# A change to a kernel

A Trainium2 kernel in raw Bass. Each change is traced through the code before it is run; then its result is given, and at the end why.

## The inputs

From the reference program:

~~~python
D_MODEL = 1024
BATCH = 1
SEQ = 256
DEPTH = 1
GLA_HEADS = 4
GLA_DK = 64
GLA_DV = 128
GLA_RANK = 16
GLA_TAU = 16.0
GLA_CHUNK = 64
MOBA_HEADS = 8
MOBA_HD = 64
MOBA_BLOCK = 256
MOBA_TOPK = 3
MOBA_QCHUNK = 64
ROPE_THETA = 10000.0
MIX_WIDTH = GLA_HEADS * GLA_DV + MOBA_HEADS * MOBA_HD
IN_SPLITS = (GLA_HEADS * GLA_DK, GLA_HEADS * GLA_DK, GLA_HEADS * GLA_DV, GLA_HEADS * GLA_DV,
             GLA_RANK, MOBA_HEADS * MOBA_HD, MOBA_HEADS * MOBA_HD, MOBA_HEADS * MOBA_HD)
IN_WIDTH = sum(IN_SPLITS)
PEER_HEADS = 8
PEER_NKEYS = 128
PEER_N = PEER_NKEYS * PEER_NKEYS
PEER_QDIM = 256
PEER_TOPK = 16
PEER_TOKCHUNK = 128
EPS = 1e-6
DEPTH_2 = 2
PLE_DIM = 256
BLOCK = 128
SB_HEADS = 8
SB_DIM = 64
SB_WIDTH = SB_HEADS * SB_DIM
HG_HEADS = 4
HG_DK = 128
HG_DV = 128
HG_QK = HG_HEADS * HG_DK
HG_V = HG_HEADS * HG_DV
HG_CHUNK = 64
AB_SPLITS = [SB_WIDTH] * 3 + [HG_QK] * 2 + [HG_V] * 2
AB_IN = sum(AB_SPLITS)
AB_OUT = SB_WIDTH + HG_V
SW_HEADS = 16
SW_KV_HEADS = 4
def setup_inputs(seed=0):
    out = dict(first_inputs(seed))
    for name, value in second_inputs(seed + 1).items():
        if name != "x":
            out[name + "_2"] = value
    return out
def setup_inputs(seed=0):
    import zlib
    import numpy as np
    out = dict(_drawn_inputs(seed))
    spreads = {}
    factors = {'gla_b_alpha': 2.838,
     'gla_out_norm_w': 4.944,
     'moba_q_norm_w': 8.0,
     'moba_k_norm_w': 8.0,
     'mix_scale': 5.554,
     'norm2_w': 25.589,
     'mix_norm_2': 3.925,
     'hg_out_norm_2': 7.07,
     'q_norm_2': 8.0,
     'k_norm_2': 8.0,
     'sinks_2': 64.0,
     'ffn_norm_2': 3.456,
     'ffn_conv_b_2': 3.612,
     'ple_norm_2': 64.0,
     'rel_bias_2': 4.992}
    for name, (base, spread) in spreads.items():
        noise = np.random.default_rng([zlib.crc32(name.encode()), seed]).standard_normal(out[name].shape)
        drawn = base * np.exp(spread * noise) if base else spread * noise
        out[name] = __import__('jax').numpy.asarray(drawn.astype(out[name].dtype))
    for name, factor in factors.items():
        out[name] = (out[name] * factor).astype(out[name].dtype)
    return out
~~~

## The kernel

This version passes the check below. Parts that the changes do not touch are left out, as marked.

~~~python
from contextlib import ExitStack
import numpy as np
import concourse.bass as bass
from concourse import mybir
F32 = mybir.dt.float32
F32R = mybir.dt.float32r
U32 = mybir.dt.uint32
ALU = mybir.AluOpType
ACT = mybir.ActivationFunctionType
AX = mybir.AxisListType.X
P = 128
D = 1024
S = 256
TT = S // P
# ... lines 15 to 17 left out
GH, GDK, GDV, GRANK, CH = 4, 64, 128, 16, 64
HD = 64
PH, NKEYS, TOPK = 8, 128, 16
UNITS = TT * PH
SWH, SWKV, WIN, NBUCK = 16, 4, 128, 32
DFF = 2816
FT = DFF // P
LEVELS = [1, 2, 4, 8, 16, 32]
BANK = 512
PLAN = [("vecs", 1), ("norm0_0", 2), ("norm0_1", 2), ("win", 2), ("gr", 1), ("conv", 1), ("relb", 1),
# ... lines 28 to 35 left out
        ("ab_4", 2), ("ab_5", 1), ("sb_C", 6), ("ab_5b", 1), ("ab_6", 1), ("hg_B", 2), ("hg_T", 4), ("ab_6b", 1), ("hg_suf", 2),
        ("sb_O", 2), ("hg_D", 2), ("hg_R3", 2), ("hg_L0", 2), ("hg_L1", 2), ("hg_R4", 2), ("hg_L2", 2), ("hg_U", 3), ("hg_L3", 2),
        ("hg_R5", 2), ("hg_L4", 2), ("hg_L5", 2),
        ("hg_O", 2),
# ... lines 40 to 48 stand in the diff
         ("proj1_0", 2), ("gate1", 2), ("proj1_1", 2)]
J, N = {}, {}
_at = 0
for _name, _n in PLAN:
    J[_name], N[_name] = _at, _n
    _at += _n
END = {k: J[k] + N[k] for k in J}
def tile_job(name, n, t):
    if name == "win":
        if n in (1, 5):
            return (J[f"win_{n}"], J[f"win_{n}b"])[t]
        return t + (J["win"] if n == 0 else J["win_2"] if n == 2 else J["win_3"] + 2 * (n - 3))
    if name in ("wout", "about", "cout"):
        return J[name + "_last"] if n == t == 1 else J[name] + 2 * t + n
    if name == "ab":
        return J[f"ab_{n}b"] if t and f"ab_{n}b" in J else J[f"ab_{n}"] + t
    if name.startswith("gate"):
        return (J[name + "_first"], J[name + "_mid"], J[name], J[name] + 1)[2 * t + n]
    if n == 2:
        return J["c_2b"] if t else J["c_2"]
    return J[name + "_first"] if n == t == 0 else J[name] + 2 * n + t - 1
# ... lines 70 to 73 left out
def shape_constants():
# ... lines 75 to 77 left out
    cols, at = [], {}
# ... lines 79 to 117 left out
def build(nc, a, out, at):
    ctx = ExitStack()
    with ctx:
        sems = {}
        def sem(name):
            if name not in sems:
                sems[name] = ctx.enter_context(nc.semaphore(name))
            return sems[name]
        def sb(name, shape, dt=F32):
            return ctx.enter_context(nc.sbuf_tensor(name, shape, dt))
        SLOT, HALF = 4096, 2048
        O_RAW, O_HI, O_LO, O_SCR, O_XN, O_X, O_T, O_PROJ, O_A, O_B, O_END = np.cumsum(
# ... lines 130 to 138 left out
        SCR = place("scratch", [P, 4096], O_SCR)
        XN = place("x_norm", [P, TT, D], O_XN)
        X = place("x_res", [P, TT, D], O_X)
# ... lines 142 to 147 left out
        PROJ = place("proj", [P, 7168], O_PROJ)
# ... lines 149 to 153 left out
        A = place("work_a", [P, 4096], O_A)
        B = place("work_b", [P, 4096], O_B)
        PHI = place("ple_hi", [P, 2, S], O_B + 1024, F32R)
        PLO = place("ple_lo", [P, 2, S], O_B + 1536, F32R)
        C = sb("consts", [P, sum(n for _, n in at.values())])
        VEC = sb("vec_cols", [P, 72])
        CONV = sb("conv_cols", [P, 2, 4 * 2 * FT])
        GAIN = sb("gain_rows", [P, 2 * GDV + 4 * HD])
        ALB = sb("alpha_bias", [P, GH * GDK])
# ... lines 163 to 168 stand in the diff
            return C[:, o:o + n]
        ident, cum, suf, incl, ones = (const(n) for n in ("ident", "cum", "suf", "incl", "ones"))
        causal_add = const("causal_add")
# ... lines 172 to 175 left out
        def root_col(t):
            return SS[:, 2 + t:3 + t]
        PAIRS = (0, 1, 2, 3)
        MIX_PAIRS = {0: PAIRS, 1: PAIRS, 2: PAIRS}
        LB_GAIN, HG_GAIN = GAIN[:, 0:GDV], GAIN[:, GDV:2 * GDV]
        QK_GAIN = [GAIN[:, 2 * GDV + n * HD:2 * GDV + (n + 1) * HD] for n in range(4)]
        proj_in = PROJ[:, 0:6144].rearrange("p (t n) -> p t n", t=TT)
        proj_ab = PROJ[:, 0:7168].rearrange("p (t n) -> p t n", t=TT)
        proj_c = PROJ[:, 0:3072].rearrange("p (t n) -> p t n", t=TT)
        BIAS = PROJ[:, 3072:7168].rearrange("p (h s) -> p h s", h=SWH)
        KDUP = A[:, 3072:4096].rearrange("p (t h d n) -> p t h d n", t=TT, h=SWKV, d=2)
        KT = B[:, 0:1024].rearrange("p (v t) -> p v t", v=4)
        QT = SCR[:, 2048:4096].rearrange("p (v t) -> p v t", v=8)
        PB = [A[:, 0:2048], SCR[:, 0:2048]]
        PT = A[:, 2048:4096].rearrange("p (b t) -> p b t", t=P)
# ... lines 191 to 196 stand in the diff
            return cols.rearrange("p (b t) -> p b t", t=P)
        M0, M1, M2 = (ROWS[:, n * SLOT:(n + 1) * SLOT] for n in (1, 3, 5))
        ST = M1[:, 0:1536].rearrange("p (c h v) -> p c h v", c=3, h=4)
        KSC = M1[:, 1536:3072].rearrange("p (c n) -> p c n", c=3)
        LEV = SCR[:, 3328:4096].rearrange("p (l t) -> p l t", l=6)
# ... lines 202 to 285 left out
        pe_done, evac_done = sem("pe_done"), sem("evac_done")
# ... lines 287 to 300 left out
        C_ORDER = [2, 0, 1]
        RING = 4
        UP_BODIES = FT // RING
        def halves(n):
            return (2 * n, 2 * n + 1)
# ... lines 306 to 334 left out
        for name, n, h, src in PIECES:
# ... lines 336 to 371 left out
        def split_lo(eng, name, n):
            w = pieces[name, n]
            eng.wait_ge(raw_loaded[w.r], w.landed)
# ... lines 375 to 383 stand in the diff
        def _(sp):
            def free(name, n):
                b = pieces[name, n].raw_before
# ... lines 387 to 389 left out
            def load(name, n):
                w = pieces[name, n]
                free(name, n)
                sp.dma_start(part(w.raw, w.src.shape[1]), w.src).then_inc(raw_loaded[w.r], 16)
# ... lines 394 to 412 left out
            for dst, src in ((LB_GAIN, a["gla_out_norm_w"]), (HG_GAIN, a["hg_out_norm_2"]), (QK_GAIN[0], a["moba_q_norm_w"]),
                             (QK_GAIN[1], a["moba_k_norm_w"]), (QK_GAIN[2], a["q_norm_2"]), (QK_GAIN[3], a["k_norm_2"]),
                             (ALB[:, :], a["gla_b_alpha"]), (SINK[:, :], a["sinks_2"])):
                sp.dma_start(dst, src[0].partition_broadcast(P)).then_inc(sem("gain_loaded"), 16)
            sp.dma_start(SCR[:, 3328:4096], a["c_levels"][:, 0:6 * P]).then_inc(sem("levels_loaded"), 16)
# ... lines 418 to 423 left out
            sp.dma_start(bias_scratch.rearrange("h (t u) -> h t u", u=PER),
                         BROW[:, 0:PER].unsqueeze(1).broadcast_to([SWH, P, PER])).then_inc(sem("bias_written"), 16)
# ... lines 426 to 446 left out
            sp.dma_start(SCR[:, 2048:2048 + 3 * P], a["c_levels"][:, 6 * P:9 * P]).then_inc(sem("spans_loaded"), 16)
# ... lines 448 to 453 left out
            def ffn_loads(l):
                def load_up(h, col):
                    src = up_w[l].rearrange("(c p) (g n) -> p c g n", p=P, g=2)
                    dst = RAW[:, h * HALF:(h + 1) * HALF].rearrange("p (c g n) -> p c g n", c=KC, g=2)
                    for g in range(2):
                        sp.dma_start(dst[:, :, g, :], src[:, :, g, bass.ds(col, P)]).then_inc(raw_loaded[h], 16)
# ... lines 460 to 500 left out
            def split(name, n, first=0):
                w = pieces[name, n]
                pool.wait_ge(raw_loaded[w.r], w.landed)
                pool.wait_ge(hi_ready[w.h], w.count)
                for c0 in range(first, HALF, BANK):
                    c = slice(c0, c0 + BANK)
                    ins = pool.tensor_tensor(w.lo[:, c], w.raw[:, c], w.hi[:, c].bitcast(F32), ALU.subtract)
                ins.then_inc(lo_ready[w.h], 1)
# ... lines 509 to 629 left out
                    pool.wait_ge(sem("att_max"), TT + 1)
# ... lines 631 to 633 left out
                    pool.wait_ge(sem("att_max"), TT + 3)
                    split("cout", 2)
        @block.scalar
        def _(act):
# ... lines 638 to 643 left out
            def root(dst, src, n):
                root_no[0] += 1
                act.wait_ge(sem("sumsq_ready"), root_no[0])
                nc.scalar.activation(dst, src, ACT.Sqrt, bias=eps_col, scale=1.0 / n).then_inc(rstd, 1)
            def x_hi(j, col=None, pairs=PAIRS, jobs=(0, 1, 2, 3)):
                for n in jobs:
                    m = pairs[n]
                    act.wait_ge(pe_done, j + n + 1)
                    if col is None:
                        ins = act.copy(XHI[:, 2 * m:2 * m + 2, :], PS[:, (j + n) % 8, :].rearrange("p (c t) -> p c t", c=2))
                    for c in range(0 if col is None else 2):
                        f = 2 * m + c
                        ins = nc.scalar.activation(XHI[:, f, :], PS[:, (j + n) % 8, c * S:(c + 1) * S], ACT.Copy,
                                                   scale=VEC[:, col + f:col + f + 1])
                    ins.then_inc(sem("x_hi_ready"), 1)
            def sqrt_table():
                nc.scalar.activation(SS[:, 94:95], eps_col, ACT.Sqrt)
            norm_no, roots = [0, 0], {}
            def norm_root(k, t, first, second):
# ... lines 663 to 665 left out
                act.wait_ge(*first)
# ... lines 667 to 672 left out
                nc.scalar.activation(SS[:, 100 + t:101 + t], SS[:, 96 + 2 * t:97 + 2 * t], ACT.Identity, bias=eps_col,
                                     scale=1.0 / D).then_inc(sem("half_mean"), 1)
                act.wait_ge(sem("squares"), 2 * root_of)
                act.wait_ge(sem("half_mean"), root_of)
                nc.scalar.activation(SS[:, 2 + t:3 + t], SS[:, 97 + 2 * t:98 + 2 * t], ACT.Sqrt, bias=SS[:, 100 + t:101 + t],
                                     scale=1.0 / D).then_inc(sem("norm_root"), 1)
# ... lines 679 to 681 left out
                act.wait_ge(sem("norm_rstd"), root_of)
                for m in range(2):
                    cols = slice(m * BANK, (m + 1) * BANK)
                    nc.scalar.activation(xn[:, t, cols], X[:, t, cols], ACT.Copy, scale=SS[:, 2 + t:3 + t]).then_inc(xn_ready[t], 1)
            def added(job):
                return (evac_done, job + 1)
            def norm_hi(k, t, parts=(0, 1)):
                for half in parts:
                    j = J[f"norm{k}_{t}"] + half
                    act.wait_ge(pe_done, j + 1)
                    for c in range(4):
                        f = 4 * half + c
                        col = NORM_COL[k] + f
                        ins = nc.scalar.activation(XHI[:, f, t * P:(t + 1) * P], PS[:, j % 8, c * P:(c + 1) * P], ACT.Copy,
                                                   scale=VEC[:, col:col + 1])
                    ins.then_inc(sem("norm_hi_ready"), 1)
            def split(name, n):
                split_hi(act, act.copy, name, n)
# ... lines 700 to 716 left out
            act.copy(W_GR_HI[:, :], SCR[:, 2048:2048 + KC * GRANK]).then_inc(sem("gr_hi_ready"), 1)
# ... lines 718 to 731 left out
            nc.scalar.activation(gB_, gB_, ACT.Exp, scale=-1.0).then_inc(sem("g_exp"), 1)
# ... lines 733 to 736 left out
            for p in halves(5):
                split("win", p)
            act.wait_ge(evac_done, tile_job("win", 4, 1) + 1)
            nc.scalar.activation(proj_in[:, :, 1024:1536], proj_in[:, :, 1024:1536], ACT.Silu).then_inc(sem("silu_gate"), 1)
            att_no = [0]
            def exp_unit(t, sink=None):
                u, cols = att_no[0], (t + 1) * P
                att_no[0] += 1
                neg_max = ATT(u)[:, 8:16]
                act.wait_ge(sem("att_max"), u + 1)
                for h in range(8):
                    w = PB[u % 2][:, h * cols:(h + 1) * cols]
                    ins = nc.scalar.activation(w, w, ACT.Exp, bias=neg_max[:, h:h + 1], scale=-1.0)
                    if h % 4 == 3:
                        ins.then_inc(sem("att_exp"), 1)
                if sink:
                    act.wait_ge(sem("sink_ready"), u - TT + 1)
                    nc.scalar.activation(ATT(u)[:, 0:8], ATT(u)[:, 0:8], ACT.Exp).then_inc(sem("sink_exp"), 1)
            def weights_out(j, t, u=None):
                for m in range(2 * (t + 1)):
                    act.wait_ge(pe_done, j + m + 1)
                    act.wait_ge(evac_done, j + m)
                    dst = PT[:, 4 * m:4 * m + 4, :] if u is None else window_weights(u, 4 * m, 4)
                    act.copy(dst, PS[:, (j + m) % 8, :].rearrange("p (b t) -> p b t", b=4)).then_inc(evac_done, 1)
# ... lines 761 to 766 left out
            def mixed(k, second):
# ... lines 768 to 770 left out
                for t in range(TT):
                    act.wait_ge(pe_done, j + t + 1)
                    nc.scalar.activation(SQ[:, t], PS[:, (j + t) % 8, :], ACT.Square).then_inc(sem("head_squares"), 1)
# ... lines 774 to 794 left out
            for m in range(3):
                j = J["subk_rest"] + m
                act.wait_ge(pe_done, j + 1)
                act.copy(SKT[:, 4 * m + 4:4 * m + 8, :], PS[:, j % 8, :].rearrange("p (b t) -> p b t", b=4)).then_inc(evac_done, 1)
            act.wait_ge(sem("head_done"), 2)
            act.copy(HEAD[:, 1], PS[:, J["query_0"] % 8, 0:2 * P]).then_inc(sem("head_copied"), 1)
            def query_cols(m):
# ... lines 802 to 804 left out
                if m == 0:
                    d, src = qT[:, 0, :, P:S], PS[:, j % 8, 2 * P:4 * P]
                else:
                    d, src = qT[:, m % 2], PS[:, j % 8, :]
                act.copy(d, src.rearrange("p (c t) -> p c t", c=2)).then_inc(evac_done, 1)
            def score_cols(m):
# ... lines 811 to 814 left out
                act.copy(SCORE_HEADS[:, t0:TT, 2 * m * P:2 * (m + 1) * P],
                         PS[:, j % 8, 2 * P * t0:].rearrange("p (t n) -> p t n", n=2 * P)).then_inc(evac_done, 1)
# ... lines 817 to 819 left out
            def weights(u, q, b):
# ... lines 821 to 825 left out
                for k in range(4):
                    ins = nc.scalar.activation(r_wt[:, b % 2, k:k + 1], r_act[:, b % 2, k:k + 1], ACT.Copy,
                                               scale=r_gate[:, q, 4 * b + k:4 * b + k + 1])
                ins.then_inc(sem("weights_ready"), 1)
            def diag(u, b, wait=True):
                act.wait_ge(sem("weights_ready"), u * 4 + (b + 1))
                if wait:
# ... lines 833 to 917 left out
            for n, L in enumerate(LEVELS[:3]):
# ... lines 919 to 921 left out
                nc.scalar.activation(e[:, :, 0:L], e[:, :, 0:L], ACT.Exp, scale=-1.0).then_inc(sem("h_relexp"), 1)
            act.wait_ge(evac_done, END["hg_suf"])
            nc.scalar.activation(hSF, hSF, ACT.Exp).then_inc(sem("h_sufexp"), 1)
            for n in range(3, 6):
                for m in range(2):
# ... lines 927 to 929 left out
                    nc.scalar.activation(hE[n][:, m * BANK:(m + 1) * BANK], PS[:, j % 8, :], ACT.Exp).then_inc(evac_done, 1)
# ... lines 931 to 935 left out
            def act_ffn(l, k, name):
                j0 = J[f"up{l}"]
                residual_norm(k, name, [(f"up{l}", 0), (f"up{l}", 1)])
                def up_copy(n):
                    p, t = n % 2, n // 2
                    act.wait_ge(sem("up_tokens_done"), 4 * l + n + 1)
                    act.copy(UP_TOKENS[:, (2 * p + t) * S:(2 * p + t + 1) * S],
                             PS[:, (j0 + 2 + 4 * t + p) % 8, 0:S]).then_inc(sem("up_copied"), 1)
# ... lines 944 to 949 left out
                def step(i, tiles, more):
                    def silu(q):
                        act.wait_ge(evac_done, i * 2 * RING + (j0 + 2 * q + 2))
                        nc.scalar.activation(CT[:, q, 0:S], CT[:, q, 0:S], ACT.Silu).then_inc(sem("silu_done"), 1)
                    for q in range(tiles):
                        if more is None or i:
                            act.wait_ge(sem("hidden_ready"), i * RING + (FT * l + q + 1 - RING))
                        act.wait_ge(pe_done, i * 2 * RING + (j0 + 2 * q + 2))
                        summed = more is None or i or q >= 2
                        if summed:
                            for o, b in up_parts(j0, q):
                                ins = act.copy(o, b[:, :, S:2 * S])
                            ins.then_inc(sem("low_copied"), 1)
                        if more is None:
                            w = pieces[f"up{l}", q]
                            act.wait_ge(raw_loaded[w.h], i * 32 + (w.landed + 32))
                            act.copy(w.hi[:, :], w.raw[:, :]).then_inc(hi_ready[w.h], 1)
                        else:
                            split(*more[q])
                        if summed:
                            act.wait_ge(sem("up_summed"), i * RING + ((FT - 2) * l + q - 1))
                        for g in range(2):
                            ins = nc.scalar.activation(CT[:, q, g * S:(g + 1) * S], PS[:, (j0 + 2 * q + g) % 8, 0:S], ACT.Identity,
                                                       bias=CONV[:, l, bass.ds(i * RING + (3 * 2 * FT + g * FT + q), 1)],
                                                       scale=CONV[:, l, bass.ds(i * RING + (2 * 2 * FT + g * FT + q), 1)])
                        ins.then_inc(sem("tap2_done"), 1)
                        if q:
                            silu(q - 1)
                    silu(tiles - 1)
# ... lines 979 to 986 left out
            def gate_sigmoid(l, n, t):
# ... lines 988 to 990 left out
                act.wait_ge(sem("norm_rstd"), roots[4 + 3 * l, t])
                nc.scalar.activation(GATE[:, t, n * BANK:(n + 1) * BANK], PS[:, j % 8, :], ACT.Sigmoid,
                                     scale=root_col(t)).then_inc(evac_done, 1)
            def act_ple(l, k):
# ... lines 995 to 1014 left out
                if l == 0:
                    norm_hi(5, 0)
                    split("c", 2)
                    sqrt_table()
                    norm_hi(5, 1)
                    norm_root(5, 1, (sem("ple_added"), 3), (sem("ple_added"), 4))
# ... lines 1021 to 1031 stand in the diff
                    act.wait_ge(evac_done, j + m)
                    act.copy(dst[:, 2 * m:2 * m + 2, :],
                             PS[:, (j + m) % 8, :].rearrange("p (c t) -> p c t", c=2)).then_inc(evac_done, 1)
            def window_key_pairs(j):
                for m in range(2):
                    act.wait_ge(pe_done, j + m + 1)
# ... lines 1038 to 1064 stand in the diff
            act_ple(1, 7)
        @block.vector
        def _(v):
            own, counts = [0], {}
            def step(ins, s=None, wait=True):
                s = s or "dve_chain"
                counts[s] = counts.get(s, 0) + 1
                ins.then_inc(sem(s), 1)
                if wait:
                    v.wait_ge(sem(s), counts[s])
            def bank(j):
                v.wait_ge(pe_done, j + 1)
                return PS[:, j % 8, :]
            def freed(ins, j, wait=False):
                ins.then_inc(evac_done, 1)
                if wait:
                    v.wait_ge(evac_done, j + 1)
            def bc(ap, n, axis=2):
                x = ap.unsqueeze(axis)
                shape = list(x.shape)
                shape[axis] = n
                return x.broadcast_to(shape)
# ... lines 1087 to 1091 left out
            def transposed(j, n, dst, col=None):
                for m in range(n):
                    src = bank(j + m)[:, :].rearrange("p (c t) -> p c t", c=2)
# ... lines 1095 to 1100 left out
            def key_pairs(j, n, dst):
                for m in range(n):
                    src = bank(j + m).rearrange("p (c t) -> p c t", c=2)
# ... lines 1104 to 1109 left out
            def x_lo(j, col=None, pairs=PAIRS):
                v.wait_ge(evac_done, j)
                for n, m in enumerate(pairs):
                    src = bank(j + n)
                    hi_no[0] += 1
                    v.wait_ge(sem("x_hi_ready"), hi_no[0])
                    if col is None:
                        ins = nc.vector.tensor_tensor(XLO[:, 2 * m:2 * m + 2, :], src.rearrange("p (c t) -> p c t", c=2),
                                                      XHI[:, 2 * m:2 * m + 2, :].bitcast(F32), ALU.subtract)
                    for c in range(0 if col is None else 2):
                        f = 2 * m + c
                        ins = nc.vector.scalar_tensor_tensor(out=XLO[:, f, :], in0=src[:, c * S:(c + 1) * S],
                                                             scalar=VEC[:, col + f:col + f + 1],
                                                             in1=XHI[:, f, :].bitcast(F32), op0=ALU.mult, op1=ALU.subtract)
                    freed(ins, j + n)
                v.wait_ge(evac_done, j + len(pairs))
            rstd_no, norm_hi_no = [0], [0]
            def norm_rstd(t):
                rstd_no[0] += 1
                v.wait_ge(sem("norm_root"), rstd_no[0])
                nc.vector.reciprocal(SS[:, 2 + t:3 + t], SS[:, 2 + t:3 + t]).then_inc(sem("norm_rstd"), 1)
            def norm_lo(k, t, parts=(0, 1)):
                v.wait_ge(evac_done, J[f"norm{k}_{t}"])
                for half in parts:
                    j = J[f"norm{k}_{t}"] + half
                    src = bank(j)
# ... lines 1136 to 1176 left out
            freed(nc.vector.tensor_copy(VEC[:, :], bank(J["vecs"])[:, 0:72]), J["vecs"], wait=True)
# ... lines 1178 to 1186 left out
            v.wait_ge(sem("norm_rstd"), rstd_no[0])
# ... lines 1188 to 1191 left out
            def early_tables():
# ... lines 1193 to 1196 left out
                freed(nc.vector.tensor_tensor(BROW, bank(J["relb"])[0:SWH, 0:384], OUTSIDE, ALU.add), J["relb"], wait=True)
# ... lines 1198 to 1200 left out
            def head_norms(view, n, ss, rs, gain, rope=None, ready=None, waiting=None, between=None):
                sq = A[:, 0:TT * n * HD].rearrange("p (t h n) -> p t h n", t=TT, n=HD)
# ... lines 1203 to 1209 left out
                for t in range(TT):
# ... lines 1211 to 1220 left out
                    step(nc.vector.tensor_tensor(x1c, x1, cos1, ALU.mult), wait=False)
                    step(nc.vector.tensor_tensor(x2s, x2, sin2, ALU.mult), wait=False)
                    step(nc.vector.tensor_tensor(x2c, x2, cos2, ALU.mult), wait=False)
                    step(nc.vector.tensor_tensor(x1s, x1, sin1, ALU.mult))
                    step(nc.vector.tensor_tensor(x1, x1c, x2s, ALU.subtract), wait=False)
# ... lines 1226 to 1233 left out
            def gla_gate():
                g2, src = (x.rearrange("p (t n) -> p t n", t=TT) for x in (gG, bank(J["alpha"])))
# ... lines 1236 to 1238 left out
                freed(ins, J["alpha"], wait=True)
# ... lines 1240 to 1244 left out
            def gla_sums():
                freed(nc.vector.tensor_copy(gB_, bank(J["gla_cum"])), J["gla_cum"])
                freed(nc.vector.tensor_copy(gS, bank(J["gla_cum"] + 1)), J["gla_cum"] + 1)
                freed(nc.vector.tensor_copy(gDECR, bank(J["gla_dec"])[:, 0:8]), J["gla_dec"], wait=True)
# ... lines 1249 to 1254 left out
            def head_norm(k, first_job, gates, dst):
                for t in range(TT):
                    j, ss, rs = first_job + t, SS[:, 8 + 4 * t:12 + 4 * t], SS[:, 16 + 4 * t:20 + 4 * t]
                    v.wait_ge(sem("head_squares"), TT * k + t + 1)
                    step(nc.vector.tensor_reduce(ss, SQ[:, t].rearrange("p (h n) -> p h n", n=GDV), AX, ALU.add), "sumsq_ready")
                    freed(nc.vector.tensor_tensor(OUTN[:, t], bank(j), gates[:, t], ALU.mult), j, True)
                    reciprocal_root(rs, rs)
                    o4, d4 = (x.rearrange("p (h n) -> p h n", n=GDV) for x in (OUTN[:, t], dst[:, t]))
                    step(nc.vector.tensor_tensor(d4, o4, bc(rs, GDV), ALU.mult), "mixed", t == 1)
            att_no = [0]
            def logits(j, t, add, sink=None, behind=None):
                u, cols = att_no[0], (t + 1) * P
                att_no[0] += 1
                per = BANK // cols
                st = ATT(u)
                v.wait_ge(evac_done, j)
                heads = PB[u % 2][:, 0:8 * cols].rearrange("p (h s) -> p h s", h=8)
                for m in range(8 // per):
                    src = bank(j + m).rearrange("p (h s) -> p h s", h=per)
                    d = heads[:, alternate(per, m), :]
                    freed(nc.vector.scalar_tensor_tensor(out=d, in0=src, scalar=-HD ** -0.5, in1=add(alternate(per, m), per, cols),
                                                         op0=ALU.mult, op1=ALU.subtract), j + m, m == 8 // per - 1)
                if behind:
                    behind()
                if sink is None:
                    step(nc.vector.tensor_reduce(st[:, 8:16], heads, AX, ALU.min), "att_max")
                else:
                    step(nc.vector.tensor_reduce(st[:, 8:16], heads, AX, ALU.min))
                    step(nc.vector.tensor_tensor(st[:, 8:16], st[:, 8:16], NEG_SINK[:, sink], ALU.min), "att_max")
                    step(nc.vector.tensor_tensor(st[:, 0:8], SINK[:, sink], st[:, 8:16], ALU.add), "sink_ready")
            def attended(u, jo, t, dst, sinks=None):
                nk = t + 1
                st = ATT(u)
                den = st[:, 16:24]
                v.wait_ge(sem("att_exp"), 2 * u + 2)
                view = PB[u % 2][:, 0:8 * nk * P].rearrange("p (h s) -> p h s", h=8)
                if jo is None:
                    step(nc.vector.tensor_reduce(den, view, AX, ALU.add))
                    if sinks is not None:
                        v.wait_ge(sem("sink_exp"), sinks)
                        step(nc.vector.tensor_tensor(den, den, st[:, 0:8], ALU.add))
                    step(nc.vector.reciprocal(den, den))
                    return
                v.wait_ge(evac_done, jo)
                src = bank(jo).rearrange("p (h n) -> p h n", h=8)
                freed(nc.vector.tensor_tensor(dst.rearrange("p (h n) -> p h n", h=8), src, bc(den, HD), ALU.mult), jo, True)
            def causal(heads, n, cols):
                return bc(causal_add[:, 2 * P - cols:2 * P], n, 1)
# ... lines 1303 to 1320 left out
            def moba_keys():
                gla_sums()
                moba_qk(1, waiting=gla_scaled, between=last_splits)
# ... lines 1324 to 1356 left out
            first = PS[:, J["score_first"] % 8, :]
            v.wait_ge(sem("head_done"), 1)
            nc.vector.tensor_copy(HEAD[:, 0], first[:, 0:2 * P]).then_inc(sem("head_copied"), 1)
            v.wait_ge(sem("head_turned"), 1)
            nc.vector.tensor_copy(qT[:, 0, :, 0:P], first[:, 2 * P:4 * P].rearrange("p (c t) -> p c t", c=2)).then_inc(sem("head_ready"), 1)
# ... lines 1362 to 1364 left out
            freed(nc.vector.tensor_copy(SCORE[:, 0:2 * P], bank(j)[:, 0:2 * P]), j, wait=True)
            ROUTE_COUNT = [1, 3, 7, 9, 12, 13, 15, 16, 18, 20, 21, 22, 23]
            def route_stage(n, u, q, early=False):
# ... lines 1368 to 1386 left out
                elif n == 4:
# ... lines 1388 to 1390 left out
                    nc.vector.tensor_tensor(cand, bc(r_sv[:, 0], TOPK), bc(r_sv[:, 1], TOPK, 1),
                                            ALU.add).then_inc(sem("route_step"), 1)
# ... lines 1393 to 1434 left out
            def tokens_to_psum(t):
                tokens, gain = (x.rearrange("p (m n) -> p m n", m=2) for x in (XN[:, t], N2W))
# ... lines 1437 to 1518 left out
            v.wait_ge(sem("norm_rstd"), rstd_no[0])
# ... lines 1520 to 1550 left out
            def sb_logits():
                at_add = at["before_add"][0]
                for m in range(6):
                    j = J["sb_Z"] + m
                    heads, cols = (2, S) if m < 4 else (4, P)
                    add = bc(C[:, at_add:at_add + cols], heads, 1)
                    src = bank(j).rearrange("p (h t) -> p h t", h=heads)
# ... lines 1558 to 1618 left out
            v.sem_inc(sem("state_ready"))
# ... lines 1620 to 1666 left out
            def ple_add(l, t):
                for m in range(2):
# ... lines 1669 to 1672 left out
                    nc.vector.tensor_tensor(d, d, g, ALU.add).then_inc(sem("ple_added"), 1)
            def vec_ple(l, k):
# ... lines 1675 to 1682 left out
                src = bank(j).rearrange("p (c t) -> p c t", c=2)
# ... lines 1684 to 1688 left out
                if l == 0:
                    norm_rstd(0)
# ... lines 1691 to 1693 left out
                if l == 0:
                    norm_lo(5, 1)
                    norm_rstd(1)
# ... lines 1697 to 1739 stand in the diff
                t, g = u % 2, u // 2
                def biased(heads, n, cols):
                    return BIAS[:, 8 * g + heads.start:8 * g + heads.stop:2, 2 * P - cols:2 * P]
                logits(J[f"sw_L{u}"], t, biased, sink=slice(8 * g, 8 * g + 8))
            def window_sums(u):
                attended(first + u, None, u % 2, None, sinks=u + 1)
# ... lines 1746 to 1768 stand in the diff
        def _(pe):
            def bank(j):
                if j >= 8:
                    pe.wait_ge(evac_done, j - 7)
                return PS[:, j % 8, :]
            def spin(j, n, cols=S):
                b = bank(j)
                for _ in range(n):
                    pe.matmul(b[:, 0:cols], ident, C[:, 0:cols], start=True, stop=True)
            def transposes(j, blocks):
                b = bank(j)
                for n, src in enumerate(blocks):
                    ins = pe.transpose(b[:, n * P:(n + 1) * P], src, ident)
                ins.then_inc(pe_done, 1)
# ... lines 1783 to 1820 left out
            def dense_tile(name, n, t, x_ready=(None, None), between=None, parts=(0, 1), low_half=None):
                j = tile_job(name, n, t)
                b = bank(j) if 0 in parts else PS[:, j % 8, :]
                for half in parts:
                    if half and between:
                        between()
                    if x_ready[half] is not None:
                        pe.wait_ge(evac_done, x_ready[half])
                    hi, lo = split_weights(name, 2 * n + half, 4)
                    for c in range(4):
                        if low_half and c == 2:
                            pe.wait_ge(low_half, half + 1)
                        f = 4 * half + c
                        ins = product(b, xs(f, slice(t * P, (t + 1) * P)), (hi[:, c, :], lo[:, c, :]), f == 0, f == KC - 1)
                if 1 in parts:
                    ins.then_inc(pe_done, 1)
# ... lines 1837 to 1867 left out
            pe.transpose(PS[:, J["vecs"], 0:72], VROW[0:72, :], ident[0:72, 0:72]).then_inc(pe_done, 1 + 2 * TT)
            spin(J["win"], 14, P)
            for t in range(TT):
                dense_tile("win", 0, t, normed(0, t), low_half=sem("win_low_half"))
# ... lines 1872 to 1931 left out
            def logits(j, t, pair, variant, queries=QT):
                cols = (t + 1) * P
                per = BANK // cols
                for m in range(0, 8 // per, 2):
                    two = [bank(j + m), bank(j + m + 1)]
                    for n in range(2 * per):
                        hh, rows = m * per + n, slice(n % 2 * HD, (n % 2 + 1) * HD)
                        ins = pe.matmul(two[n % 2][:, n // 2 * cols:(n // 2 + 1) * cols], queries[rows, pair(hh), t * P:(t + 1) * P],
                                        KT[rows, variant(hh), 0:cols], start=True, stop=True)
                        if n // 2 == per - 1:
                            ins.then_inc(pe_done, 1)
            def attention_T(u, jp, t):
                for m in range(2 * (t + 1)):
                    pe.wait_ge(sem("att_exp"), 2 * u + 1 + m // (t + 1))
                    transposes(jp + m, [PB[u % 2][:, (4 * m + n) * P:(4 * m + n + 1) * P] for n in range(4)])
            def attended(jp, jo, t, values, weight=lambda b: PT[:, b, :]):
                nk = t + 1
                b = bank(jo)
                for h in range(8):
                    if h * nk % 4 == 0:
                        pe.wait_ge(evac_done, jp + h * nk // 4 + 1)
                    for k in range(nk):
                        ins = pe.matmul(b[:, h * HD:(h + 1) * HD], weight(h * nk + k), values(k, h),
                                        start=(k == 0), stop=(k == nk - 1))
# ... lines 1956 to 2202 left out
            def ffn(l, k, ple):
# ... lines 2204 to 2230 left out
                def down_tile(n, t):
# ... lines 2232 to 2235 left out
                    for r in range(2):
                        c = 2 * n + r
                        for m in range(2):
                            cols = slice(m * BANK, (m + 1) * BANK)
# ... lines 2240 to 2254 left out
            def ple(l, k):
# ... lines 2256 to 2260 left out
                def proj(t):
# ... lines 2262 to 2264 left out
                    for m in range(2):
                        cols = slice(m * BANK, (m + 1) * BANK)
# ... lines 2267 to 2278 left out
            dense_tile("c", 0, 0, normed(5, 0), lambda: norm_T(5, 1))
            dense_tile("c", 0, 1, normed(5, 1))
            dense_chunk("c", 1)
# ... lines 2282 to 2294 stand in the diff
            def window_out(u):
                g = u // 2
                attended(J[f"sw_P{u}"], J[f"sw_O{u}"], u % 2,
                         lambda k, h: proj_c[:, k, 1280 + ((8 * g + h) // 4) * HD:1280 + ((8 * g + h) // 4 + 1) * HD],
                         lambda b: window_weights(u, b)[:, 0, :])
            def window_mixed(g, j):
                pe.wait_ge(evac_done, END[f"sw_O{2 * g + 1}"])
# ... lines 2302 to 2324 stand in the diff
                           lambda: window_mixed(1, J["mix2b"]), lambda: up_tokens(1, 1, 0))
            ffn(1, 6, 7)
            ple(1, 7)
# ... lines 2328 to 2349 left out
~~~

## The check

Each version is built for the chip and then run in the instruction-level simulator with its race detector on. The run must end, and the outputs must be finite and agree with the reference within bounds. A version can fail by a data race, a semaphore race, a deadlock, NaN or inf, wrong values, a read of memory that it has not written, or a refusal by the build. The simulator fills memory that was never written with NaN and refuses most reads of bytes that still belong to an earlier tile.

## Change 1, to the kernel above

~~~diff
--- before.py
+++ after.py
@@ -40,9 +40,9 @@
         ("mix1", 4), ("about", 3), ("norm3_0", 2), ("about_last", 1), ("norm3_1", 2), ("up0", 2 * FT),
         ("down0_0", 2), ("norm4_0", 2), ("down0_1", 2), ("pT0", 1), ("gate0_first", 1), ("norm4_1", 2), ("gate0_mid", 1),
         ("proj0_0", 2), ("gate0", 2), ("norm5_0", 2), ("proj0_1", 2),
-        ("norm5_1", 2), ("c_first", 1), ("c", 3), ("sw_K", 2), ("c_2", 1), ("sw_Q0", 2), ("c_2b", 1),
-        ("sw_L0", 2), ("sw_L1", 4), ("sw_P0", 2), ("sw_O0", 1), ("sw_Q1", 2), ("sw_P1", 4), ("sw_L2", 2), ("sw_L3", 4),
-        ("sw_P2", 2), ("sw_O1", 1), ("sw_P3", 4), ("sw_O2", 1), ("mix2", 2), ("sw_O3", 1), ("mix2b", 2)]
+        ("norm5_1", 2), ("c_first", 1), ("c", 3), ("sw_K", 2), ("sw_Q0", 2), ("c_2", 1), ("c_2b", 1),
+        ("sw_L0", 2), ("sw_L1", 4), ("sw_Q1", 2), ("sw_L2", 2), ("sw_P0", 2), ("sw_O0", 1), ("sw_L3", 4), ("sw_P1", 4),
+        ("sw_P2", 2), ("sw_O1", 1), ("sw_O2", 1), ("sw_P3", 4), ("mix2", 2), ("sw_O3", 1), ("mix2b", 2)]
 SW_UNITS = 4
 PLAN += [("cout", 3), ("norm6_0", 2), ("cout_last", 1), ("norm6_1", 2), ("up1", 2 * FT),
          ("down1_0", 2), ("norm7_0", 2), ("down1_1", 2), ("pT1", 1), ("gate1_first", 1), ("norm7_1", 2), ("gate1_mid", 1),
@@ -163,6 +163,7 @@
         SINK = sb("sink_rows", [P, SWH])
         NEG_SINK = sb("neg_sink_rows", [P, SWH])
         SS = sb("stats", [P, 120])
+        LATE_STATS = sb("late_stats", [P, 48])
         PS = ctx.enter_context(nc.psum_tensor("ps", [P, 8, BANK], F32))
         def const(name):
             o, n = at[name]
@@ -191,6 +192,8 @@
         def alternate(per, m):
             first = 2 * per * (m // 2) + m % 2
             return slice(first, first + 2 * per - 1, 2)
+        WINDOW_SQUARES = [[A[:, 0:256], A[:, 256:512]], [A[:, 512:1024], A[:, 1024:1536]], [B[:, 1024:1536], B[:, 1536:2048]]]
+        QK_PRODUCT = QK_GAIN[3]
         def window_weights(u, b, n=1):
             o = b % 8 * P
             cols = proj_c[:, b // 8, o:o + n * P] if u % 2 else A[:, 2048 + o:2048 + o + n * P]
@@ -375,9 +378,11 @@
             eng.wait_ge(hi_ready[w.h], w.count)
             eng.tensor_tensor(w.lo[:, :], w.raw[:, :], w.hi[:, :].bitcast(F32), ALU.subtract).then_inc(lo_ready[w.h], 1)
         def window_stats(block, t):
-            ss, rs, n = ((8, 56, 8), (104, 72, 8), (40, 48, 4))[block]
+            ss, rs, n = ((40, 48, 4), (8, 56, 8), (104, 72, 8))[block]
             return SS[:, ss + n * t:ss + n * (t + 1)], SS[:, rs + n * t:rs + n * (t + 1)]
         def ATT(u):
+            if u >= 4:
+                return LATE_STATS[:, 24 * (u % 2):24 + 24 * (u % 2)]
             return SS[:, 8 + 24 * (u % 2):32 + 24 * (u % 2)]
         block = ctx.enter_context(nc.Block())
         @block.sync
@@ -1021,11 +1026,14 @@
                     split("c", 3)
             act_ffn(0, 3, "about")
             act_ple(0, 4)
-            def window_roots(block):
-                for t in range(TT):
-                    root(*window_stats(block, t)[::-1], HD)
-            def window_root(block, t):
-                root(*window_stats(block, t)[::-1], HD)
+            def window_square(n, t):
+                j = tile_job("c", n, t)
+                act.wait_ge(pe_done, j + 1)
+                act.wait_ge(sem("norm_rstd"), roots[5, t])
+                nc.scalar.activation(WINDOW_SQUARES[n][t], PS[:, j % 8, 0:BANK if n else 256], ACT.Square,
+                                     scale=root_col(t)).then_inc(sem("window_squares"), 1)
+            def window_root(n, t):
+                root(*window_stats(n, t)[::-1], HD)
             def window_columns(j, n, dst):
                 for m in range(n):
                     act.wait_ge(pe_done, j + m + 1)
@@ -1038,27 +1046,32 @@
                     act.wait_ge(evac_done, j + m)
                     act.copy(KT[:, 2 * m:2 * m + 2, :], PS[:, (j + m) % 8, :].rearrange("p (c t) -> p c t", c=2)).then_inc(evac_done, 1)
             for t in range(TT):
-                window_root(2, t)
+                window_square(0, t)
+                window_root(0, t)
             for p in range(4, 6):
                 split("c", p)
             for t in range(TT):
-                window_root(0, t)
+                window_square(1, t)
+                window_root(1, t)
             window_key_pairs(J["sw_K"])
             window_columns(J["sw_Q0"], 2, QT[:, 0:4])
-            window_root(1, 0)
-            for p in halves(0):
-                split("cout", p)
-            window_root(1, 1)
+            window_square(2, 0)
+            window_root(2, 0)
+            split("cout", 0)
+            window_square(2, 1)
+            window_root(2, 1)
+            split("cout", 1)
+            window_columns(J["sw_Q1"], 2, QT[:, 4:8])
             exp_unit(0, sink=True)
             weights_out(J["sw_P0"], 0, 0)
             exp_unit(1, sink=True)
-            window_columns(J["sw_Q1"], 2, QT[:, 4:8])
+            exp_unit(0, sink=True)
             weights_out(J["sw_P1"], 1, 1)
+            weights_out(J["sw_P2"], 0, 2)
+            exp_unit(1, sink=True)
+            weights_out(J["sw_P3"], 1, 3)
+            x_hi(J["mix2"], jobs=(0, 1))
             split("cout", 2)
-            for u in range(2, SW_UNITS):
-                exp_unit(u % 2, sink=True)
-                weights_out(J[f"sw_P{u}"], u % 2, u)
-            x_hi(J["mix2"], jobs=(0, 1))
             split("cout", 3)
             x_hi(J["mix2b"] - 2, jobs=(2, 3))
             act_ffn(1, 6, "cout")
@@ -1697,43 +1710,38 @@
                     v.wait_ge(sem("norm_rstd"), rstd_no[0])
             vec_ffn(0, 3, "about")
             vec_ple(0, 4)
-            def window_norm(block, t, ready=None, between=None):
-                n = SWKV if block == 2 else 8
-                x = proj_c[:, t, 512 * block:512 * block + n * HD].rearrange("p (h n) -> p h n", n=HD)
-                sq = A[:, 0:n * HD].rearrange("p (h n) -> p h n", n=HD)
-                ss, rs = window_stats(block, t)
-                step(nc.vector.tensor_tensor(sq, x, x, ALU.mult))
-                step(nc.vector.tensor_reduce(ss, sq, AX, ALU.add), "sumsq_ready")
-                if between:
-                    between()
+            sq_no = [0]
+            def window_norm(n, t):
+                j = tile_job("c", n, t)
+                heads = 8 if n else SWKV
+                ss, rs = window_stats(n, t)
+                sq_no[0] += 1
+                v.wait_ge(sem("window_squares"), sq_no[0])
+                step(nc.vector.tensor_reduce(ss, WINDOW_SQUARES[n][t].rearrange("p (h n) -> p h n", n=HD), AX, ALU.add), "sumsq_ready")
+                src = bank(j)
+                if n == 0:
+                    step(nc.vector.tensor_scalar(proj_c[:, t, 1280:1536], src[:, 256:512], root_col(t), None, ALU.mult), wait=False)
                 reciprocal_root(rs, rs)
-                step(nc.vector.tensor_tensor(x, x, bc(rs, HD), ALU.mult))
-                step(nc.vector.tensor_tensor(x, x, bc(QK_GAIN[3 if block == 2 else 2], n, 1), ALU.mult), ready)
-                return x
-            def window_columns(m, t):
-                j = tile_job("c", m, t)
-                c = C_ORDER[m]
-                freed(nc.vector.tensor_scalar(proj_c[:, t, c * BANK:(c + 1) * BANK], bank(j), root_col(t), None, ALU.mult), j, wait=True)
-            def window_keys(t):
-                keys = window_norm(2, t)
-                step(nc.vector.tensor_copy(KDUP[:, t], bc(keys, 2)), "keys_ready")
+                first = 512 * (n - 1) if n else 1024
+                d3, s3 = (x.rearrange("p (h n) -> p h n", n=HD) for x in (proj_c[:, t, first:first + heads * HD], src[:, 0:heads * HD]))
+                v.wait_ge(evac_done, j)
+                freed(nc.vector.scalar_tensor_tensor(out=d3, in0=s3, scalar=root_col(t), in1=bc(rs, HD), op0=ALU.mult, op1=ALU.mult), j, True)
+                if n == 0:
+                    gain = QK_PRODUCT.unsqueeze(1).unsqueeze(1).broadcast_to([P, SWKV, 2, HD])
+                    step(nc.vector.tensor_tensor(KDUP[:, t], bc(d3, 2), gain, ALU.mult), "keys_ready")
+                else:
+                    v.sem_inc(sem("queries_ready"))
             v.wait_ge(sem("gain_loaded"), 16 * 8)
             step(nc.vector.tensor_scalar(NEG_SINK[:, :], SINK[:, :], -1.0, None, ALU.mult))
-            window_columns(0, 0)
+            step(nc.vector.tensor_tensor(QK_PRODUCT, QK_GAIN[2], QK_GAIN[3], ALU.mult))
+            window_norm(0, 0)
             split_lo(v, "c", 3)
-            window_keys(0)
-            window_columns(0, 1)
-            window_keys(1)
+            window_norm(0, 1)
             for p in halves(2):
                 split_lo(v, "c", p)
-            for t in range(TT):
-                window_columns(1, t)
-                window_norm(0, t, "queries_ready")
-            v.wait_ge(evac_done, J["c_2"])
-            window_columns(2, 0)
-            window_norm(1, 0, "queries_ready")
-            v.wait_ge(evac_done, J["c_2b"])
-            window_columns(2, 1)
+            for n in range(1, 3):
+                for t in range(TT):
+                    window_norm(n, t)
             v.wait_ge(sem("bias_loaded"), 16)
             first = att_no[0]
             def window_logits(u):
@@ -1746,23 +1754,23 @@
             def window_out(u):
                 t, g = u % 2, u // 2
                 attended(first + u, J[f"sw_O{u}"], t, XN[:, t, g * 512:(g + 1) * 512])
-            def first_logits():
-                for u in range(2):
-                    window_logits(u)
-            window_norm(1, 1, "queries_ready", first_logits)
+            window_logits(0)
+            window_logits(1)
             window_sums(0)
+            v.wait_ge(pe_done, END["sw_P0"])
+            window_logits(2)
             window_out(0)
+            v.wait_ge(pe_done, END["sw_P1"])
+            window_logits(3)
             window_sums(1)
-            window_logits(2)
-            window_logits(3)
             window_out(1)
             window_sums(2)
+            window_out(2)
             window_sums(3)
-            window_out(2)
             x_lo(J["mix2"], pairs=(0, 1))
             window_out(3)
+            x_lo(J["mix2b"], pairs=(2, 3))
             split_lo(v, "cout", 3)
-            x_lo(J["mix2b"], pairs=(2, 3))
             vec_ffn(1, 6, "cout")
             vec_ple(1, 7)
         @block.tensor
@@ -2282,13 +2290,12 @@
             pe.wait_ge(sem("keys_ready"), TT)
             for m in range(2):
                 transposes(J["sw_K"] + m, [KDUP[:, t, 2 * m + c].rearrange("p d n -> p (d n)") for c in range(2) for t in range(TT)])
-            dense_tile("c", 2, 0)
             def window_queries(block):
                 pe.wait_ge(sem("queries_ready"), TT * (block + 1))
                 qk_T(J[f"sw_Q{block}"], columns(proj_c, 512 * block, 4))
             def window_logits(u):
                 t, g = u % 2, u // 2
-                pe.wait_ge(evac_done, END[f"sw_Q{g}"])
+                pe.wait_ge(evac_done, max(END["sw_K"], END[f"sw_Q{g}"]))
                 logits(J[f"sw_L{u}"], t, lambda h: (8 * g + h) // 2, lambda h: (8 * g + h) // 4)
             def window_T(u):
                 attention_T(TT + u, J[f"sw_P{u}"], u % 2)
@@ -2302,23 +2309,22 @@
                 qk_T(j, columns_of_tiles(4 * g))
             def columns_of_tiles(c0):
                 return [lambda t, c=c: XN[:, t, c * P:(c + 1) * P] for c in range(c0, c0 + 4)]
-            dense_tile("c", 2, 1, between=lambda: window_queries(0))
+            dense_tile("c", 2, 0, between=lambda: window_queries(0))
+            dense_tile("c", 2, 1)
             window_logits(0)
             window_logits(1)
-            spin(J["sw_P0"], 6)
+            window_queries(1)
+            spin(J["sw_L2"], 2)
+            window_logits(2)
             window_T(0)
-            spin(J["sw_O0"], 2)
             window_out(0)
-            window_queries(1)
+            window_logits(3)
             window_T(1)
-            window_logits(2)
-            window_logits(3)
-            spin(J["sw_P2"], 7)
             window_T(2)
             window_out(1)
+            window_out(2)
             spin(J["sw_P3"], 2)
             window_T(3)
-            window_out(2)
             window_mixed(0, J["mix2"])
             window_out(3)
             residual_dense("cout", 6, (END["mix2"], END["mix2b"]), lambda: up_tokens(1, 0, 0),
~~~

### Trace

1. Hunks in order.
- PLAN: sw_Q0 now precedes c_2. Q1 and L2 precede P0, L3 precedes P1, O2 precedes P3.
- LATE_STATS [P,48] is new.
- WINDOW_SQUARES lies over A[0:1536] and B[1024:2048]; QK_PRODUCT aliases QK_GAIN[3].
- window_stats is reindexed, and `ATT(u>=4)` moves to LATE_STATS.
- ACT gains window_square, and its copies, exps and splits are reordered.
- DVE's window_norm is rewritten, and logits, sums and outs are reordered.
- PE's order changes and two spins change.

2. Job numbers relative to c_first=0: c 1-3, sw_K 4-5, Q0 6-7, c_2 8, c_2b 9, L0 10-11, L1 12-15, Q1 16-17, L2 18-19, P0 20-21, O0 22, L3 23-26, P1 27-30, P2 31-32, O1 33, O2 34, P3 35-38, mix2 39-40, O3 41, mix2b 42-43. The total stays 44. PE completes in this order: in `dense_tile("c", 2, 0, between=...)` Q0 finishes before half 1 of c_2.

3. Does window_square meet its operands? ACT waits `pe_done, j + 1` and norm_rstd, then squares 256 columns (n=0) or 512. DVE waits window_squares 1..6 before reading the bank, so the two reads of one bank are ordered. The B[1024:2048] squares overwrite PHI/PLO after c_2 is complete; PE's earlier matmuls complete in program order, so their reads are over. The root_col scale inside Square gives the squares of the scaled row, as intended.

4. Is the norm arithmetic right? Keys are x·root·rs times gain[2]·gain[3], and queries are x·root·rs. Their dot product equals the old one. `QK_PRODUCT` is written in place elementwise after gain_loaded 128, then waited on dve_chain. KDUP[:, t], bc(d3,2) and gain all have shape [P,4,2,64]. The scalar_tensor_tensor has one PSUM tensor (s3) and one SBUF tensor (rs), which is legal: a Vector instruction may take one tensor input from PSUM.

5. Can evac_done be met by the wrong increment? DVE waits `evac_done, j`, frees, and waits j+1. For job 8 it waits for 8, which needs ACT's K and Q0 copies; the Q0 copies need queries_ready 2, given after jobs 2 and 3. ACT's K copy waits 4. `v.sem_inc(sem("queries_ready"))` follows the wait for j+1, so the projected columns are written. The counts 2 and 4 match PE's waits.

6. Stats columns: block 0 uses 40-55, block 1 uses 8-23 and 56-71, block 2 uses 104-119 and 72-87. Logits write 8-55 only after all six norms. Units 4 and 5 take LATE_STATS[0:24] and [24:48], so their stats do not destroy those of units 2 and 3. LATE_STATS adds only 192 bytes per partition.

7. Does the new order deadlock? ACT copies Q1 after evac_done 16 and 17, reached by DVE's L0/L1 and its own first Q1 copy. PE's L2 waits 18. PE T0 waits att_exp 5, and its banks wait 13 and 14. DVE's wait for END P0 (22) is then met; it frees 18 and 19, ACT copies 20 and 21, and O0 frees 22. PE L3 needs at most 19, and T1's last bank needs 23. DVE's wait for END P1 (31) is met and 23-26 are freed. ACT then copies 27-32. O1 and O2 free 33 and 34 before P3's first copy waits for 35. The chain closes.

8. Are the weight buffers reused safely? Unit 2's weights go to A[2048:3072] after pe_done 32, beyond O0. Unit 3's go to proj_c after pe_done 36, beyond O1. Unit 1's overwrite the query columns after P1, beyond Q1.

9. What about the logit buffers, `PB[u % 2]`? The attention counter starts at TT=2 here (PE uses `attention_T(TT + u, ...)`), so window units 0 and 2 use PB[0], and 1 and 3 use PB[1]. For PB[0], DVE runs `window_sums(0)`, waits `pe_done, END["sw_P0"]`, then `window_logits(2)`. The sum and PE's transposes have both finished reading, so that pair is sound.

10. For PB[1] the order is `v.wait_ge(pe_done, END["sw_P1"])`, `window_logits(3)`, `window_sums(1)`. The wait protects PE's reading, but not the denominator. window_logits(3) writes 8×256=2048 columns of PB[1] for counter 5. window_sums(1) then calls attended(3, None, ...), whose view is `PB[u % 2][:, 0:8 * nk * P]`, the same 2048 columns. Its waits are `att_exp, 8` and sink_exp 2, both about unit 1's old exponentials. Those were overwritten, so den holds sums from unit 3's data instead.

11. Is that read at least ordered with ACT? exp_unit for counter 5 waits `att_max, 6`, given inside window_logits(3) before window_sums(1) begins. ACT's earlier work is weights_out P1 and P2. P1 needs pe_done 28-31 and evac_done 27-30; P2 needs pe_done 32-33 and evac_done 31-32. PE's T2 needs att_exp 9 and 10 and evac_done up to 25. None of these increments comes from DVE after window_sums(1). So ACT's in-place `nc.scalar.activation(w, w, ACT.Exp, ...)` on PB[1] has no wait covering DVE's reduce. DVE does not wait for att_exp 12 before the reduce either. A read and a write of SCR[0:2048] by two engines stand unordered. ACT's six copies may separate them in time, but they are not a synchronisation.

12. Remaining places: ACT splits cout 2 and 3 before x_hi(mix2b). DVE's split_lo of cout 3, now last, has its hi from ACT already. DVE's x_lo(mix2) frees 39-40 before O3 waits for 41. The slot rules of the splits are left out; nothing printed fails there.

13. Weighing: the new tail order breaks PB[1]. Unit 1's denominator is wrong on every schedule, and its attention rows would miss the reference. Before any output comparison, the same reduce is unordered against ACT's exp of unit 3, which the race detector should report during the run. The forecast is a data race on SCR[0:2048], with certain wrong values behind it.

Verdict before the run: it fails with a data race (chance of passing: 3 in 100).

### Result

The version failed with a data race.

~~~text
RaceCondition: Single-core race (core 0)
WRITE(scratch_53) without proper synchronization with prior op READ(scratch_53) which is DVE instruction #1544, but this WRITE is only synchronized with DVE instructions through #1542.
Prior Instruction I-5336 : DVE TensorReduce wait:S[att_exp]>=8 out=[dt.float32@stats_set+48:[[120, 128], [1, 8]]] in=[dt.float32@scratch_53_set:[[4096, 128], [256, 8], [1, 256]]] op=AluOpType.add axis=AxisListType.X  update:S[dve_chain]++1
Current Instruction I-2757 : ACT Activation wait:S[att_max]>=6 out=[dt.float32@scratch_53_set:[[4096, 128], [1, 256]]] in=[dt.float32@scratch_53_set:[[4096, 128], [1, 256]], dt.float32@late_stats_set+32:[[48, 128], [1, 1]], -1, 0] func=ActivationFunctionType.Exp 
~~~

## Trying a fix

Steps 10 and 11 found it: the TensorReduce waiting att_exp>=8 is `window_sums(1)`, and the Activation waiting att_max>=6 is counter 5's exp on scratch. The sum must precede `window_logits(3)`, which both overwrites PB[1] and releases that exp; an extra wait on ACT would leave wrong values.

~~~diff
--- before.py
+++ after.py
@@ -1761,7 +1761,7 @@
             window_logits(2)
             window_out(0)
+            window_sums(1)
             v.wait_ge(pe_done, END["sw_P1"])
             window_logits(3)
-            window_sums(1)
             window_out(1)
             window_sums(2)
~~~

The sum now reads unit 1's exponentials, and its dve_chain waits finish before PB[1] is overwritten and att_max reaches 6. Its waits, att_exp 8 and sink_exp 2, come from ACT's unit 1 exp, which needs only `window_logits(1)` and the P0 copies, so no cycle appears. Denominator columns SS[48:56] are apart from LATE_STATS. The remaining risk is a second fault in the reordered tail or left-out slot rules. Chance of passing: 88 in 100.

The patched version passed the check.

The pass confirms the cause, and the patch cures the fault: the sum reads unit 1's weights before they are overwritten, and the later `att_max` increment orders ACT's exp behind it. The patched version was not run on a chip. It gives up only the placing of `window_logits(3)` ahead of `window_sums(1)`; both still precede `window_out(1)`. PB[0] already has its sum before its overwrite. No other hunk was tested alone.

## Why change 1 failed

An increment can order what its engine had finished before it, not what the engine does after it. In the kernel before the change, `window_sums(1)` ran ahead of `window_logits(3)`, so the wait for the maximum covered the read. The rule comes from the message and the Trainium skill's page "Trainium Architecture — The Big Picture", which says that engines synchronize only through semaphores. A chip would be harmed: DVE's overwrite precedes DVE's sum, so unit 1's denominator is wrong whatever ACT does.

The trace in hindsight. The forecast was right, by the right cause. Steps 10 and 11 decided it. One count in step 1 is false: it says that two spins change, but the diff removes three (`sw_P0`, `sw_O0`, `sw_P2`) and adds one (`sw_L2`). Nothing in the verdict rests on it. Unit 1's wrong denominator was not run to an output comparison in the failing version; the patched version cannot have it from this overwrite, since the sum now comes first. The pass supports the closures of steps 3 to 6 and 8, whose lines the patched version keeps. It supports step 7 with `window_sums(1)` placed before the wait for `END["sw_P1"]`; both `pe_done` waits stay. Step 12 left the split slot rules to unprinted lines, and the pass shows no fault there.

To carry over. When a write to a shared buffer is moved, check every reader of the older contents, on the writing engine too: here the wait for the PE transposes did not cover the VectorE reduce. An increment made before a read cannot by itself order another engine's write behind that read.
